# A change to a kernel

A Trainium2 kernel in Tile. Each change is traced through the code before it is run; then its result is given, and at the end why.

## The inputs

From the reference program:

~~~python
D_MODEL = 1024
BATCH = 1
SEQ = 256
DEPTH = 1
CHUNK = 64
N_MEM = 256
N_BRANCH = 4
MIX_W = D_MODEL // 2
CONV_WIDTH = 31
GLA_H = 4
GLA_DK = MIX_W // (2 * GLA_H)
GLA_DV = MIX_W // GLA_H
GLA_LOWRANK = 16
GLA_TAU = 16.0
SB_DH = 64
SB_H = MIX_W // SB_DH
SB_BLOCK = 128
LRU_BLOCKS = 8
LRU_BW = MIX_W // LRU_BLOCKS
LRU_CONV = 4
LRU_C = 8.0
MEM_H = 4
MEM_DH = D_MODEL // MEM_H
N_EXPERTS = 32
TOP_K = 4
MOE_FF = D_MODEL
SWIGLU_LIMIT = 7.0
SWIGLU_ALPHA = 1.702
MOE_BLOCK = 128
LN_EPS = 1e-5
DEEPNORM_ALPHA = (2 * DEPTH) ** 0.25
DEEPNORM_BETA = (8 * DEPTH) ** -0.25
IN_SIZES = (MIX_W, MIX_W,
            GLA_H * GLA_DK, GLA_H * GLA_DK, GLA_H * GLA_DV, GLA_H * GLA_DV, GLA_LOWRANK,
            SB_H * SB_DH, SB_H * SB_DH, SB_H * SB_DH,
            MIX_W, MIX_W,
            N_BRANCH * D_MODEL)
IN_COLS = sum(IN_SIZES)
SPLIT_POINTS = tuple(int(v) for v in np.cumsum(IN_SIZES)[:-1])
kernel_name = "hybrid_streaming_encoder_deepnorm_moe"
~~~

The reference program's inputs, by name, type and shape:

~~~text
x: float32 [1, 256, 1024]
mem: float32 [1, 256, 1024]
ln0_g: float32 [1024]
ln0_b: float32 [1024]
w_in: float32 [1, 1024, 9232]
b_in: float32 [1, 9232]
conv_a_w: float32 [1, 31, 512]
conv_a_b: float32 [1, 512]
ln_a_g: float32 [1, 512]
ln_a_b: float32 [1, 512]
gla_wa2: float32 [1, 16, 256]
gla_ba: float32 [1, 256]
gla_norm_g: float32 [1, 128]
conv_d_w: float32 [1, 4, 512]
conv_d_b: float32 [1, 512]
lru_wa: float32 [1, 8, 64, 64]
lru_ba: float32 [1, 512]
lru_wx: float32 [1, 8, 64, 64]
lru_bx: float32 [1, 512]
lru_lambda: float32 [1, 512]
w_branch: float32 [1, 4, 512, 1024]
w_out: float32 [1, 1024, 1024]
b_out: float32 [1, 1024]
ln1_g: float32 [1, 1024]
ln1_b: float32 [1, 1024]
ca_wq: float32 [1, 1024, 1024]
ca_wk: float32 [1, 1024, 1024]
ca_wv: float32 [1, 1024, 1024]
ca_wo: float32 [1, 1024, 1024]
ln2_g: float32 [1, 1024]
ln2_b: float32 [1, 1024]
router_w: float32 [1, 1024, 32]
router_b: float32 [1, 32]
moe_w1: float32 [1, 32, 1024, 2048]
moe_b1: float32 [1, 32, 2048]
moe_w2: float32 [1, 32, 1024, 1024]
moe_b2: float32 [1, 32, 1024]
ln3_g: float32 [1, 1024]
ln3_b: float32 [1, 1024]
~~~

## The kernel

This version passes the check below. Parts that the changes do not touch are left out, as marked.

~~~python
from contextlib import ExitStack
import concourse.bass as bass
import concourse.tile as tile
from concourse import mybir
from concourse._compat import with_exitstack
F32 = mybir.dt.float32
F32R = mybir.dt.float32r
BF16 = mybir.dt.bfloat16
I32 = mybir.dt.int32
AF = mybir.ActivationFunctionType
ALU = mybir.AluOpType
AX = mybir.AxisListType
ET = mybir.EngineType
PSUM = bass.MemoryType.PSUM
P = 128
D = 1024
T = 256
# ... lines 18 to 26 stand in the diff
LIMIT = 7.0
NEG = -1.0e30
BIG = 1024.0
_COLS = {}
_n = 0
for _name, _w in (("b0", 20), ("b1", 52), ("blr", 1), ("ln0g", 8), ("ln0b", 8), ("caw", 124), ("cab", 4),
                  ("lnag", 4), ("lnab", 4), ("gba", 2), ("gng", 1), ("cdw", 16), ("cdb", 4), ("lba", 4),
                  ("lbx", 4), ("lam", 4), ("ln1g", 8), ("ln1b", 8), ("ln2g", 8), ("ln2b", 8)):
    _COLS[_name] = _n
    _n += _w
NCOL = _n
@with_exitstack
def hybrid_layer_kernel(ctx: ExitStack, tc: tile.TileContext, t, dbg=None):
    nc = tc.nc
    V, A, G, PE, S = nc.vector, nc.scalar, nc.gpsimd, nc.tensor, nc.sync
    ctx.enter_context(tc.manual_schedule())
    def dump(name, ap):
        if dbg and name in dbg:
            S.dma_start(dbg[name], ap)
    xrow = t["x"].rearrange("b (n p) d -> p (b n) d", p=P)
    cp = ctx.enter_context(tc.tile_pool(name="consts", bufs=1))
    slots = {}
    def open_ring(names, **kw):
        pool = ctx.enter_context(tc.tile_pool(name="ring_" + names[0], bufs=1, reuse_waits="tile", **kw))
        slots.update((n, pool) for n in names)
    def slot(where, shape, name, dt=F32):
        return slots[where].tile(shape, dt, tag=where, name=name)
# ... lines 54 to 56 left out
    pax = pre.enter_context(tc.tile_pool(name="pax", bufs=2, space=PSUM, reuse_waits="tile"))
# ... lines 58 to 63 left out
    xt = [xp.tile([P, D], F32, tag="xt", bufs=2, name=f"xt{i}") for i in range(NT)]
    for i in range(NT):
        S.dma_start(xt[i], xrow[:, i, :])
    cols = cp.tile([P, NCOL], F32, name="cols")
    def col(name, j=0, rows=P):
        o = _COLS[name] + j
        return cols[:rows, o:o + 1]
    def bias_col(c):
        return col("b0", c // P) if c < 2560 else col("b1", (c - 2576) // P)
    ident = cp.tile([P, P], F32, name="ident")
    G.memset(ident, 0.0)
    G.affine_select(out=ident, in_=ident, compare_op=ALU.not_equal, fill=1.0, base=0, pattern=[[-1, P]],
                    channel_multiplier=1)
    eps = cp.tile([P, 1], F32, name="eps")
    G.memset(eps, EPS)
    def aggr(pool, st, tag):
        mv = pool.tile([P, 2], F32, tag=tag + "mv", name=tag + "mv", bufs=2)
        V.bn_aggr(mv, st)
        rstd = pool.tile([P, 1], F32, tag=tag + "rs", name=tag + "rs", bufs=2)
        A.activation(rstd, mv[:, 1:2], AF.Sqrt, bias=eps)
# ... lines 84 to 87 left out
    def split(src, hi, lo):
        A.copy(hi, src)
        V.tensor_tensor(lo, src, hi.bitcast(F32), ALU.subtract)
    def mm3(out, wa, xa, ks, first=True, last=True):
        (wh, wl), (xh, xl) = wa, xa
        for i in ks:
            PE.matmul(out, wh(i), xh(i), start=first and i == ks[0], stop=False)
        for i in ks:
            PE.matmul(out, wh(i), xl(i), start=False, stop=False)
        for i in ks:
            PE.matmul(out, wl(i), xh(i), start=False, stop=last and i == ks[-1])
    class Unit:
# ... lines 100 to 102 left out
        def load(self):
            where = "m" if self.i == 2 else f"raw{(self.i - (self.i > 2)) % 2}"
            self.raw = slot(where, [P, self.k * self.c], "w_f")
            S.dma_start(self.raw, self.src)
        def split(self):
            hi = slot(f"hi{self.i % 3}", [P, self.k * self.c], "w_hi", F32R)
            lo = slot(f"lo{self.i % 3}", [P, self.k * self.c], "w_lo", F32R)
            n = self.k * self.c * POOL_PART // 16
            if self.i == 0:
                A.copy(hi[:, :D], self.raw[:, :D])
                V.tensor_copy(hi[:, D:], self.raw[:, D:])
                n = 2 * D
            else:
                A.copy(hi, self.raw)
            if n:
                G.tensor_tensor(lo[:, :n], self.raw[:, :n], hi.bitcast(F32)[:, :n], ALU.subtract)
# ... lines 119 to 123 left out
    def advance():
        for c in sorted(chains, key=lambda c: c is conv[0]):
            if c is conv[0] and heavy:
                heavy.pop()
                continue
            try:
                next(c)
# ... lines 131 to 136 left out
    def prime(nl, ns):
# ... lines 138 to 140 left out
        while st_["split"] < min(ns, len(queue)):
            queue[st_["split"]].split()
            st_["split"] += 1
    def step(n=1):
        for _ in range(n):
# ... lines 146 to 150 left out
            next(r)
            advance()
            for _ in r:
                pass
            st_["done"] += 1
    def cm(ps, j, w, x, k, off=0):
        sl = slice(off + j * P, off + (j + 1) * P)
        mm3(ps[:, j, :], (lambda i: w[0][:, i, sl], lambda i: w[1][:, i, sl]),
            (lambda i: x[0][:, i, :], lambda i: x[1][:, i, :]), range(k))
    def tm(ps, n, w, x, k):
        sl = slice(n * P, (n + 1) * P)
# ... lines 162 to 168 left out
    def to_cm(xn, n, dst, g, b, alloc=None):
        for q in range(2):
            ps = alloc() if alloc else pax.tile([P, 4, P], F32, tag="ax", name="ps_tr")
            for j in range(4):
                k = 4 * q + j
                PE.transpose(ps[:, j, :], xn[:, k * P:(k + 1) * P], ident)
            for j in range(4):
                k = 4 * q + j
                o = dst[:, k, n * P:(n + 1) * P]
                if q:
                    V.tensor_scalar(o, ps[:, j, :], col(g, k), col(b, k), ALU.mult, ALU.add)
                else:
                    A.activation(o, ps[:, j, :], AF.Identity, bias=col(b, k), scale=col(g, k))
# ... lines 182 to 185 left out
    def unit_in(q, f, token_major=False):
# ... lines 187 to 193 left out
        queue.append(Unit(wi[q], KD, 256, run))
# ... lines 195 to 197 left out
    held = {}
# ... lines 199 to 202 left out
    def eva_g(q):
        def f(ps):
            sg = ttile(ap, 512, "a_sg").rearrange("p (b t) -> p b t", b=2)
            for j in range(2):
                c = 2 * q + j
                A.activation(sg[:, j, :], ps[:, j, :], AF.Sigmoid, bias=bias_col(512 + c * P))
                V.scalar_tensor_tensor(u[:, c, 30:286], held["v", q][:, j, :], bias_col(c * P), sg[:, j, :], ALU.add, ALU.mult)
        return f
    def ttile(pool, n, tag, bufs=None, dt=F32):
# ... lines 212 to 250 left out
    G.affine_select(out=ntri, in_=nones, compare_op=ALU.is_ge, fill=0.0, base=0, pattern=[[-1, P]],
                    channel_multiplier=1)
# ... lines 253 to 256 left out
    for j in (0, 2):
        G.affine_select(out=zmask[:, j, :], in_=zmask[:, j, :], compare_op=ALU.is_gt, fill=NEG, base=0,
                        pattern=[[1, P]], channel_multiplier=-1)
    cmaskf = bp.tile([P, P], F32, name="cmaskf")
    G.memset(cmaskf, 1.0)
    G.affine_select(out=cmaskf, in_=cmaskf, compare_op=ALU.is_ge, fill=0.0, base=0, pattern=[[1, P]],
                    channel_multiplier=-1)
# ... lines 264 to 303 left out
    def chain_a():
        sq = b4(ttile(ap, 4 * T, "u", dt=F32))
        ps_m = pax.tile([P, T], F32, tag="ax", name="ps_am")
# ... lines 307 to 312 left out
        ps_m = pax.tile([P, T], F32, tag="ax", name="ps_av")
        for c in range(4):
            PE.matmul(ps_m, ones, sq[:, c, :], start=c == 0, stop=c == 3)
        rs = ttile(ap, T, "a_rs")
# ... lines 317 to 350 left out
    def chain_c():
# ... lines 352 to 354 left out
        for hp in range(5):
            args, sps = [], []
            if hp < 4:
                for par in range(2):
                    rows = slice(par * 64, par * 64 + 64)
# ... lines 360 to 369 left out
            ws = []
# ... lines 371 to 389 left out
                ps = pax.tile([P, T], F32, tag="ax", name="ps_yc")
# ... lines 391 to 410 left out
        ps_l = pax.tile([16, T], F32, tag="ax", name="ps_lr")
# ... lines 412 to 416 left out
        ps_x = pax.tile([P, 2, T], F32, tag="ax", name="ps_ga")
# ... lines 418 to 423 left out
        A.activation(e2, e2, AF.Exp, scale=-1.0)
        A.activation(e2, e2, AF.Ln, bias=1.0)
# ... lines 426 to 431 left out
        A.activation(e1, b16, AF.Exp, scale=1.0 / 16.0)
        A.activation(e2, b16, AF.Exp, scale=-1.0 / 16.0)
        A.activation(e3, e3, AF.Exp, scale=1.0 / 16.0)
# ... lines 435 to 457 left out
    def chain_b():
# ... lines 459 to 462 left out
        for par in range(2):
            ps = pax.tile([P, 4, P], F32, tag="ax", name="ps_st")
            rows = slice(par * 64, (par + 1) * 64)
# ... lines 466 to 475 left out
        ps = pax.tile([P, 4, P], F32, tag="ax", name="ps_ke")
# ... lines 477 to 484 left out
        for c in range(3):
            ps = pax.tile([P, 2, P], F32, tag="ax", name="ps_kv")
            n, rows = c // 2, slice((c % 2) * 64, (c % 2) * 64 + 64)
# ... lines 488 to 498 left out
        for n in range(NT):
            for par in range(2):
                hr = slice(par * 64, par * 64 + 64)
                ps = pax.tile([P, 2, P], F32, tag="ax", name="ps_o")
                for j in range(2):
                    h = 2 * j + par
                    PE.matmul(ps[:, j, :], st[:, n, h, :], vb[:, n, h * P:(h + 1) * P], start=True, stop=False,
                              skip_group_check=True)
# ... lines 507 to 560 left out
    def chain_d():
# ... lines 562 to 571 left out
        A.activation(l_e, l_e, AF.Exp, scale=-1.0)
# ... lines 573 to 591 left out
        for m in range(2):
            for q in range(2):
                ps = psum()
                for j in range(2):
                    c = 2 * q + j
                    for par in range(2):
                        rows = slice(par * 64, (par + 1) * 64)
                        PE.matmul(ps[rows, j, :], lru[rows, m, c, :], xc[rows, c, :], start=True, stop=True,
                                  skip_group_check=True)
# ... lines 601 to 616 left out
        A.activation(th, th, AF.Sqrt, scale=-1.0)
# ... lines 618 to 642 left out
            g = ap.tile([P, 2, T], F32, tag="gate", name="gate", bufs=4)
# ... lines 644 to 647 left out
    def unit_wb(n, hf, first):
# ... lines 649 to 663 left out
        queue.append(Unit(t["w_branch"][2 * n + hf], 4, 512, run))
# ... lines 665 to 679 left out
    for i, n in enumerate((2, 1, 3, 0)):
# ... lines 681 to 696 left out
    chains.append(chain_b0())
# ... lines 698 to 700 left out
    chains.append(conv[0])
    until(7)
    chains.append(chain_c())
    until(16)
    chains.append(chain_d())
    until(18)
    sil_ready.append(1)
    merged = slot("m", [P, KD, T], "merged")
# ... lines 709 to 717 left out
    assert not chains, chains
# ... lines 719 to 722 left out
    p3 = small.enter_context(tc.tile_pool(name="p3", bufs=1, side="right", reuse_waits="tile"))
    def bcast(name):
        o = p3.tile([P, D], F32, tag="bcast", name="bc_" + name, bufs=4)
        S.dma_start(o, t[name].rearrange("(o d) -> o d", o=1).to_broadcast([P, D]))
        return o
    mf = slot("f", [P, KD, T], "memT_f")
    mTh, mTl = (slot(x, [P, KD, T], "memT_" + x, F32R) for x in ("x0", "x1"))
    mx = (mTh, mTl)
    h = slot("h", [P, NT, D], "h")
    st1 = [p3.tile([P, 4, 6], F32, tag="st", bufs=4, name=f"st1{n}") for n in range(NT)]
    def chain_mem():
        S.dma_start(mf, t["memT"])
        S.dma_start(h, xrow)
        g0, b0, bo = bcast("ln0_g"), bcast("ln0_b"), bcast("b_out")
        for q in range(4):
            yield
            yield
            sl = slice(2 * q, 2 * q + 2)
            split(mf[:, sl, :], mTh[:, sl, :], mTl[:, sl, :])
            if q < 2:
                V.tensor_scalar(h[:, q, :], h[:, q, :], *mr0[q], ALU.subtract, ALU.mult)
                G.tensor_tensor(h[:, q, :], h[:, q, :], g0, ALU.mult)
            else:
                G.tensor_tensor(h[:, q - 2, :], h[:, q - 2, :], b0, ALU.add)
        yield
        for n in range(NT):
            yield
            V.scalar_tensor_tensor(h[:, n, :], h[:, n, :], ALPHA, bo, ALU.mult, ALU.add)
    def unit_k(q):
        def run(w):
# ... lines 753 to 756 left out
            A.copy(kT[:, 2 * q:2 * q + 2, :], ps)
        queue.append(Unit(t["ca_wk"][q], KD, 256, run))
    def unit_out(q):
        def run(w):
            sl = slice(q * 256, (q + 1) * 256)
# ... lines 762 to 765 left out
            for n in range(NT):
                V.tensor_tensor(h[:, n, sl], h[:, n, sl], ps[:, n, :], ALU.add)
                V.bn_stats(st1[n][:, q, :], h[:, n, sl])
        queue.append(Unit(t["w_out"][q], KD, 256, run))
    def unit_q(q):
        def run(w):
# ... lines 772 to 775 left out
            A.activation(qT[:, 2 * q:2 * q + 2, :], ps, AF.Copy, scale=0.0625)
            chains.append(chain_att(q))
        queue.append(Unit(t["ca_wq"][q], KD, 256, run))
    def unit_v(q):
        def run(w):
# ... lines 781 to 785 left out
            v_done.append(q)
        queue.append(Unit(t["ca_wv"][q], KD, 256, run))
    def half(ps, n, w, ks, first, last):
        sl = slice(n * P, (n + 1) * P)
        mm3(ps, (lambda i: oT[0][:, i, sl], lambda i: oT[1][:, i, sl]),
            (lambda i: w[0][:, i, :], lambda i: w[1][:, i, :]), ks, first, last)
    def eva_o(q, n, ps):
        sl = slice(q * 256, (q + 1) * 256)
        V.scalar_tensor_tensor(h[:, n, sl], h[:, n, sl], ALPHA, ps, ALU.mult, ALU.add)
        V.bn_stats(st2[n][:, q, :], h[:, n, sl])
    def unit_o(q):
        def run(w):
            ps = [psum()[:, 0, :] for _ in range(NT)]
# ... lines 799 to 805 left out
            elif q == 1:
# ... lines 807 to 811 left out
            elif q == 2:
                w2 = (w, queue[st_["done"] + 1].w)
                pss = (ps, [psum()[:, 0, :] for _ in range(NT)])
                for n in range(NT):
                    for i in range(2):
                        half(pss[i][n], n, w2[i], range(8), True, True)
                        eva_o(2 + i, n, pss[i][n])
# ... lines 819 to 825 left out
        queue.append(Unit(t["ca_wo"][q], KD, 256, run))
    unit_k(0)
    for q in range(4):
        unit_out(q)
    for q in range(1, 4):
        unit_k(q)
    for q in range(4):
        unit_q(q)
    for q in range(4):
        unit_v(q)
    for q in range(4):
        unit_o(q)
    chains.append(chain_a())
    chains.append(chain_mem())
    until(NMIX)
    assert not chains, chains
    dump("merged", merged)
    br.close()
    open_ring(["k", "v", "ah", "al", "e1", "e2", "b"])
    rt = ctx.enter_context(tc.tile_pool(name="routing", bufs=1, reuse_waits="tile"))
    merged_x = (slot("ah", [P, KD, T], "merged_hi", F32R), slot("al", [P, KD, T], "merged_lo", F32R))
    for q in range(4):
        sl = slice(2 * q, 2 * q + 2)
        split(merged[:, sl, :], merged_x[0][:, sl, :], merged_x[1][:, sl, :])
# ... lines 850 to 877 stand in the diff
    b1f = slot("e1", [96, 2 * D], "b1f")
# ... lines 879 to 889 stand in the diff
        G.memset(tri, 1.0)
# ... lines 891 to 904 stand in the diff
        yield
        for rows in (96, 64, 32):
            for q in range(2):
                yield
                sl = slice(q * D, (q + 1) * D)
                A.copy(b1s[:rows, sl], b1f[:rows, sl])
                if rows > 32:
                    V.tensor_tensor(b1f[:rows - 32, sl], b1f[:rows - 32, sl], b1s[:rows - 32, sl], ALU.subtract)
        S.dma_start(b2, t["moe_b2"])
    chains.append(chain_const())
    step(5)
    h1x = (slot("ah", [P, KD, T], "h1T_hi", F32R), slot("al", [P, KD, T], "h1T_lo", F32R))
    hf = slot("f", [P, KD, T], "h1T_f")
    g1, b1 = bcast("ln1_g"), bcast("ln1_b")
    def chain_ln1():
        mr = [aggr(p3, st1[n], "l1") for n in range(NT)]
        for n in range(NT):
            norm(h[:, n, :], *mr[n])
        yield
        to_cm(h[:, 0, :], 0, hf, "ln1g", "ln1b")
        yield
        to_cm(h[:, 1, :], 1, hf, "ln1g", "ln1b")
        for q in range(2):
            sl = slice(4 * q, 4 * q + 4)
            split(hf[:, sl, :], h1x[0][:, sl, :], h1x[1][:, sl, :])
        for n in range(NT):
            G.tensor_tensor(h[:, n, :], h[:, n, :], g1, ALU.mult)
            G.tensor_tensor(h[:, n, :], h[:, n, :], b1, ALU.add)
            dump(f"h1_{n}", h[:, n, :])
    chains.append(chain_ln1())
    step(3)
    qT = slot("m", [P, KD, T], "qT")
    v_done = []
    oT = []
    def chain_att(hd):
        yield
        pr = p3.tile([P, NT, T], F32, tag="pr", name="pr", bufs=4)
        ps = pax.tile([P, NT, T], F32, tag="ax", name="ps_sc")
        for n in range(NT):
            for j in range(2):
                PE.matmul(ps[:, n, :], qT[:, 2 * hd + j, n * P:(n + 1) * P], kT[:, 2 * hd + j, :], start=j == 0, stop=j == 1)
        mx_ = p3.tile([P, NT], F32, tag="mx", name="mx", bufs=2)
        sm = p3.tile([P, NT], F32, tag="sm", name="sm", bufs=2)
        V.tensor_reduce(mx_, ps, AX.X, ALU.max, negate=True)
        for n in range(NT):
            A.activation(pr[:, n, :], ps[:, n, :], AF.Exp, bias=mx_[:, n:n + 1], accum_out=sm[:, n:n + 1])
        V.reciprocal(sm, sm)
        V.tensor_tensor(pr, pr, sm[:, :, None].to_broadcast([P, NT, T]), ALU.mult)
        while hd not in v_done:
            yield
        pt = p3.tile([P, 2, T], F32, tag="pt", name="pt", bufs=2)
        ps = pax.tile([P, 2, T], F32, tag="ax", name="ps_pt")
        for n in range(NT):
            for m in range(2):
                PE.transpose(ps[:, m, n * P:(n + 1) * P], pr[:, n, m * P:(m + 1) * P], ident)
        V.tensor_copy(pt, ps)
        yield
        if not oT:
            oT.extend([slot("ah", [P, KD, T], "oT_hi", F32R), slot("al", [P, KD, T], "oT_lo", F32R)])
        ps = pax.tile([P, 2, T], F32, tag="ax", name="ps_ov")
        for j in range(2):
            for m in range(2):
                PE.matmul(ps[:, j, :], vm[:, m, (2 * hd + j) * P:(2 * hd + j + 1) * P], pt[:, m, :], start=m == 0, stop=m == 1)
        sl = slice(2 * hd, 2 * hd + 2)
        split(ps, oT[0][:, sl, :], oT[1][:, sl, :])
    step(4)
    load_experts(3)
    step(4)
    load_experts(5)
    st2 = [p3.tile([P, 4, 6], F32, tag="st", bufs=4, name=f"st2{n}") for n in range(NT)]
    scr = p3.tile([P, 1], F32, name="scr")
    h2T = [None]
    def ln2_norm(n):
        norm(h[:, n, :], *aggr(p3, st2[n], "l2"))
    def ln2_in(n):
        to_cm(h[:, n, :], n, h2T[0], "ln2g", "ln2b", lambda: psum()[:, :, :].rearrange("p a (b c) -> p (a b) c", c=P))
    step(2)
# ... lines 982 to 994 stand in the diff
        ps = pax.tile([P, NE], F32, tag="ax", name="ps_lg")
        for k in range(KD):
            PE.matmul(ps, h2T[0][:, k, n * P:(n + 1) * P], rw[:, k, :], start=k == 0, stop=k == KD - 1)
        return ps
    def choose(n, ps):
        lg, m8, eq, ceq, nd, ex, sm, m, ng = (r("lg"), r("m8", 8), r("eq"), r("ceq"), r("nd", 4), r("ex"),
                                              r("sum", 1), r("mask"), r("ng", 1))
        V.tensor_tensor(lg, ps, rb, ALU.add)
        dump(f"lg_{n}", lg)
        V.max(m8, lg)
        thr = m8[:, 3:4]
        V.tensor_scalar(eq, lg, thr, None, ALU.is_equal)
        V.tensor_scalar(nd, m8[:, 0:4], thr, None, ALU.is_equal)
        V.tensor_reduce(sm, nd, AX.X, ALU.add)
        yield
        V.tensor_tensor_scan(ceq, ones32, eq, 0.0, ALU.mult, ALU.add)
        V.tensor_scalar(ng, m8[:, 0:1], -1.0, None, ALU.mult)
# ... lines 1012 to 1018 stand in the diff
        if n:
            PE.matmul(ps, onesb, mskb[:, 0, :], start=True, stop=False)
        PE.matmul(ps, tri, mskb[:, n, :], start=n == 0, stop=True)
        V.scalar_tensor_tensor(key[:, n, :], m, -BIG, ps, ALU.mult, ALU.add)
    def gates_of(n, m, ex):
        s2 = r("s2", 1)
        V.scalar_tensor_tensor(ex, ex, 1.0, m, ALU.mult, ALU.mult, accum_out=s2)
        V.reciprocal(s2, s2)
        V.tensor_scalar(gate[:, n, :], ex, s2, None, ALU.mult)
    A.activation(scr, eps, AF.Exp)
    c0 = choose(0, logits(0))
    next(c0)
    ln2_in(1)
    m0, ex0 = next(c0)
    pm4s.close()
    pacc = ctx.enter_context(tc.tile_pool(name="pacc", bufs=1, space=PSUM, side="right", reuse_waits="tile"))
    acc = [[pacc.tile([P, 512], F32, name=f"acc{n}{q}") for q in range(2)] for n in range(NT)]
    def residual(n):
# ... lines 1037 to 1051 stand in the diff
    c1 = choose(1, lg1)
# ... lines 1053 to 1231 stand in the diff
    S.dma_start(g3, t["ln3_g"].rearrange("(o d) -> o d", o=1).to_broadcast([P, D]))
    S.dma_start(b3_, t["ln3_b"].rearrange("(o d) -> o d", o=1).to_broadcast([P, D]))
    orow = t["out"].rearrange("b (n p) d -> p (b n) d", p=P)
    r = slot(next(free), [P, NT, D], "r")
    st = [mp.tile([P, 2, 6], F32, name=f"l3st{n}") for n in range(NT)]
    mr = []
    def sl(q):
        return slice(q * 512, (q + 1) * 512)
    def stats(n, q):
        V.bn_stats(st[n][:, q, :], acc[n][q])
        if q:
            mr.append(aggr(mp, st[n], "l3"))
    def centre(n, q):
        V.scalar_tensor_tensor(r[:, n, sl(q)], acc[n][q], mr[n][0], g3[:, sl(q)], ALU.subtract, ALU.mult)
    def scale(n, q):
        o = r[:, n, sl(q)]
        if q == 0:
            V.scalar_tensor_tensor(o, o, mr[n][1], b3_[:, sl(q)], ALU.mult, ALU.add)
        else:
            A.mul(o, o, mr[n][1])
            G.tensor_tensor(o, o, b3_[:, sl(q)], ALU.add)
    def store(n, q):
        S.dma_start(orow[:, n, sl(q)], r[:, n, sl(q)])
# ... lines 1255 to 1258 left out
    scale(0, 1)
# ... lines 1260 to 1264 left out
    scale(1, 1)
    centre(0, 0)
    scale(0, 0)
# ... lines 1268 to 1270 left out
    scale(1, 0)
    store(1, 0)
def _tiles(np, w, cols):
    k, n = w.shape
    a = w.reshape(k // P, P, n // cols, cols).transpose(2, 1, 0, 3)
    return np.ascontiguousarray(a).reshape(n // cols, P, k // P * cols)
def _layout(inputs):
# ... lines 1278 to 1290 left out
    out = {
# ... lines 1292 to 1300 left out
        "router_w": i["router_w"][0].reshape(KD, P, NE).transpose(1, 0, 2), "router_b": i["router_b"][0],
        "ln0_g": i["ln0_g"], "ln0_b": i["ln0_b"], "b_out": i["b_out"][0],
        "moe_w1": i["moe_w1"][0], "moe_b1": i["moe_b1"][0], "moe_w2": i["moe_w2"][0], "moe_b2": i["moe_b2"][0],
        **{f"ln{l}_{c}": i[f"ln{l}_{c}"][0] for l in (1, 2, 3) for c in "gb"},
    }
    return {k: np.ascontiguousarray(v) for k, v in out.items()}
_OUTS = [("out", (1, T, D), "float32")]
def kernel(**inputs):
# ... lines 1309 to 1313 left out
    for name, a in _layout(inputs).items():
        arrays[f"in_{name}"] = a
        aps[name] = nc.dram_tensor(f"in_{name}", a.shape, mybir.dt.from_np(a.dtype), kind="ExternalInput").ap()
    for name, shape, dtype in _OUTS:
        aps[name] = nc.dram_tensor(name, shape, mybir.dt.from_np(np.dtype(dtype)), kind="ExternalOutput").ap()
# ... lines 1319 to 1322 left out
~~~

## The check

Each version is built for the chip and then run in the instruction-level simulator with its race detector on. The run must end, and the outputs must be finite and agree with the reference within bounds. A version can fail by a data race, a semaphore race, a deadlock, NaN or inf, wrong values, a read of memory that it has not written, or a refusal by the build. The simulator fills memory that was never written with NaN and refuses most reads of bytes that still belong to an earlier tile. Tile gives a tile its slot at its first write; tiles of one tag take their slots in the order in which the code first writes them, while other ready work may be reordered; a deadlock over slots is found when the kernel is built.

## Change 1, to the kernel above

~~~diff
--- before.py
+++ after.py
@@ -18,9 +18,12 @@
 NT = 2
 KD = 8
 NE = 32
-CAP = 64
+CAPS = [128] * 5 + [64] * 11 + [32] * 16
+GROUPS = "ABBABABABABCBSB"
+KINDS = {"A": (128,), "B": (64, 32, 32), "C": (64, 64), "S": (64,)}
+FB = 64
+MORE_AT = 16
 POOL_PART = 5
-JOIN = 4
 EPS = 1e-5
 ALPHA = 2.0 ** 0.25
 GATE_ALPHA = 1.702
@@ -850,28 +853,42 @@
     kT = slot("k", [P, KD, T], "kT")
     vm = slot("v", [P, NT, D], "vm")
     ring = ["e1", "e2", "f", "x0", "x1", "k", "m", "raw0", "raw1", "hi1", "lo1", "hi2", "lo2", "hi0", "lo0", "ah", "al", "b", "n"]
-    ring_order = ring + (ring[:JOIN] + ["v"] + ring[JOIN:]) * (12 * NE // len(ring))
+    ring_order = ring * (12 * NE // len(ring) + 2)
+    free_ranks = {c: [r for r in range(NE) if CAPS[r] == c] for c in set(CAPS)}
+    groups = []
+    for kind in GROUPS:
+        groups.append([(free_ranks[c].pop(0), c) for c in KINDS[kind]])
+    assert not any(free_ranks.values()), free_ranks
+    units = [u for g in groups for u in g]
     stream = []
-    for e in range(NE + 1):
-        if e < NE:
-            stream += [(0, e, k) for k in range(KD)]
-        if e != 1:
-            stream += [(1, max(e - 1, 0), k) for k in range(KD // 2)]
-    w1, w2 = [[] for _ in range(NE)], [[] for _ in range(NE)]
+    for i, (r, _) in enumerate(units + [(None, 0)]):
+        if r is not None:
+            stream += [(0, r, k) for k in range(KD)]
+        if i != 1:
+            stream += [(1, units[max(i - 1, 0)][0], k) for k in range(KD // 2)]
+    w1, w2, index = [[] for _ in range(NE)], [[] for _ in range(NE)], {0: 0}
     loaded = [0]
+    def expert_rows(name, r, rows, e=None):
+        if r == 0:
+            return t[name][0, rows, :]
+        if e is None:
+            if r not in index:
+                index[r] = nc.values_load(order[0:1, r:r + 1], engines=[ET.SP], min_val=0, max_val=NE - 1)
+            e = index[r]
+        return t[name][bass.ds(e, 1), rows, :].rearrange("o p c -> (o p) c")
     def load_experts(n):
         while loaded[0] < min(n, len(stream)):
             where = ring_order[loaded[0]]
-            which, e, k = stream[loaded[0]]
+            which, r, k = stream[loaded[0]]
             loaded[0] += 1
             if which == 0:
                 w = slot(where, [P, 2 * D], "w1")
-                S.dma_start(w, t["moe_w1"][e, k * P:(k + 1) * P, :])
-                w1[e].append(w)
+                S.dma_start(w, expert_rows("moe_w1", r, slice(k * P, (k + 1) * P)))
+                w1[r].append(w)
             else:
                 w = slot(where, [P, 2, D], "w2")
-                S.dma_start(w, t["moe_w2"][e, k * 256:(k + 1) * 256, :].rearrange("(j p) c -> p j c", p=P))
-                w2[e].append(w)
+                S.dma_start(w, expert_rows("moe_w2", r, slice(k * 256, (k + 1) * 256)).rearrange("(j p) c -> p j c", p=P))
+                w2[r].append(w)
     misc = slot("b", [P, 2 * D], "misc")
     rw = misc[:, 0:KD * NE].rearrange("p (k e) -> p k e", k=KD)
     rb = misc[:, KD * NE:(KD + 1) * NE]
@@ -879,11 +896,15 @@
     tri = p3.tile([P, P], BF16, name="tri")
     onesb = p3.tile([P, P], BF16, name="onesb")
     ones32 = p3.tile([P, NE], F32, name="ones32")
-    iota = rt.tile([P, T], F32, name="iota")
+    iota = rt.tile([P, T + FB], F32, name="iota")
     aident = rt.tile([P, P], F32, name="aident")
     b12 = rt.tile([P, 2 * D], BF16, name="b12")
     b1s, b2 = b12[:96], b12[96:].bitcast(F32)
-    sel = rt.tile([96, NE], BF16, name="sel")
+    sel = rt.tile([P, NE], BF16, name="sel")
+    self_ = p3.tile([P, NE], F32, name="selF")
+    tie = p3.tile([P, NE + 1], F32, name="tie")
+    ecol = p3.tile([P, 2], BF16, name="ecol")
+    caps = p3.tile([1, NE], F32, name="caps")
     def chain_const():
         S.dma_start(rw, t["router_w"])
         S.dma_start(rb, t["router_b"].rearrange("(o d) -> o d", o=1).to_broadcast([P, NE]))
@@ -891,14 +912,22 @@
         G.affine_select(out=tri, in_=tri, compare_op=ALU.is_gt, fill=0.0, base=0, pattern=[[1, P]], channel_multiplier=-1)
         G.memset(onesb, 1.0)
         G.memset(ones32, 1.0)
-        G.iota(iota, pattern=[[1, T]], base=-int(BIG), channel_multiplier=0, allow_small_or_imprecise_dtypes=True)
+        G.iota(iota, pattern=[[1, T + FB]], base=-int(BIG), channel_multiplier=0, allow_small_or_imprecise_dtypes=True)
         G.memset(aident, 0.0)
         G.affine_select(out=aident, in_=aident, compare_op=ALU.not_equal, fill=ALPHA, base=0, pattern=[[-1, P]],
                         channel_multiplier=1)
-        G.memset(sel, 0.0)
-        for j in range(3):
-            G.affine_select(out=sel, in_=sel, compare_op=ALU.not_equal, fill=1.0, base=-32 * j, pattern=[[-1, NE]],
-                            channel_multiplier=1)
+        G.iota(tie[:, :NE], pattern=[[-1, NE]], base=NE - 1, channel_multiplier=0, allow_small_or_imprecise_dtypes=True)
+        G.iota(tie[:, NE:], pattern=[[0, 1]], base=NE - 1, channel_multiplier=-1, allow_small_or_imprecise_dtypes=True)
+        G.iota(ecol[:, 0:1], pattern=[[0, 1]], base=0, channel_multiplier=1, allow_small_or_imprecise_dtypes=True)
+        for j in range(4):
+            rows = slice(32 * j, 32 * j + 32)
+            if j:
+                G.tensor_scalar(tie[rows, NE:], tie[rows, NE:], float(32 * j), None, ALU.add)
+            G.memset(tie[32 * j:32 * j + 1, NE:], BIG * BIG)
+        G.memset(tie[:, 0:1], BIG * BIG)
+        for c in sorted(set(CAPS)):
+            ranks = [r for r in range(NE) if CAPS[r] == c]
+            G.memset(caps[:, ranks[0]:ranks[-1] + 1], float(c))
         for j in range(3):
             S.dma_start(b1f[32 * j:32 * j + 32, :], t["moe_b1"])
         yield
@@ -982,13 +1011,17 @@
     assert not chains, chains
     h2T[0] = slot("v", [P, KD, T], "h2T")
     A.activation(scr, eps, AF.Sqrt)
-    load_experts(len(ring) - 2)
+    load_experts(12)
     step(2)
     ln2_norm(1)
-    gate = rt.tile([P, NT, NE], F32, name="gate")
-    key = rt.tile([P, NT, NE], F32, name="key")
-    mskb = p3.tile([P, NT, NE], BF16, name="mskb")
-    cnt = rt.tile([1, NE], I32, name="cnt")
+    gate = p3.tile([P, NT, NE], F32, name="gate")
+    key = p3.tile([P, NT, NE], F32, name="key")
+    mskb4 = p3.tile([P, NT, 4 * NE], BF16, name="mskb")
+    mskb = mskb4[:, :, :NE]
+    order = rt.tile([1, 2 * NE + 1], I32, name="order")
+    kg = rt.tile([P, 2, NT, NE], F32, name="kg")
+    kgT = rt.tile([P, 2 * T], F32, name="kgT")[96:]
+    gT = kgT[:, T:]
     def r(nm, w=NE):
         return p3.tile([P, w], F32, tag="r_" + nm, name="r_" + nm, bufs=2)
     def logits(n):
@@ -1012,7 +1045,7 @@
         V.scalar_tensor_tensor(eq, ceq, sm, eq, ALU.is_le, ALU.mult)
         A.activation(ex, lg, AF.Exp, bias=ng)
         V.scalar_tensor_tensor(m, lg, thr, eq, ALU.is_gt, ALU.add)
-        V.tensor_copy(mskb[:, n, :], m)
+        V.tensor_copy(mskb4[:, n, :].rearrange("p (j e) -> p j e", j=4), m[:, None, :].to_broadcast([P, 4, NE]))
         yield m, ex
     def place(n, m):
         ps = pax.tile([P, NE], F32, tag="ax", name="ps_pos")
@@ -1037,15 +1070,32 @@
         for k in range(KD):
             PE.matmul(acc[n][k // 4][:, k % 4 * P:(k % 4 + 1) * P], h2T[0][:, k, n * P:(n + 1) * P], aident,
                       start=k % 4 == 0, stop=False, skip_group_check=True)
-    def onehot(sg, e0, blk):
-        ne = sg.shape[2]
+    def onehot(sg, key, group):
         for n in range(NT):
-            V.tensor_tensor(sg[:, n], iota[:, None, blk * CAP:(blk + 1) * CAP].to_broadcast([P, ne, CAP]),
-                            key[:, n, e0:e0 + ne, None].to_broadcast([P, ne, CAP]), ALU.is_equal)
-            yield
-        yield
-    sg0 = rt.tile([P, NT, 2, CAP], F32, tag="sg2", name="sg2")
-    one0 = onehot(sg0, 0, 0)
+            c0 = 0
+            for cap in sorted({c for _, c in group}, reverse=True):
+                rs = [r for r, c in group if c == cap]
+                w = len(rs) * cap
+                V.tensor_tensor(sg[:, n, c0:c0 + w].rearrange("p (e s) -> p e s", s=cap),
+                                iota[:, None, :cap].to_broadcast([P, len(rs), cap]),
+                                key[:, n, rs[0]:rs[-1] + 1, None].to_broadcast([P, len(rs), cap]), ALU.is_equal)
+                c0 += w
+            yield
+        yield
+    def gather_mm(pss, sg, w):
+        for k in range(KD):
+            for n in range(NT):
+                PE.matmul(pss[k // 4][:, k % 4 * w:(k % 4 + 1) * w], h[:, n, k * P:(k + 1) * P], sg[:, n, :w],
+                          start=n == 0 and k % 4 == 0, stop=n == NT - 1, skip_group_check=True)
+    def gather_out(pss, xg, w):
+        for k in range(KD):
+            o, ps = xg[:, k, :w], pss[k // 4][:, k % 4 * w:(k % 4 + 1) * w]
+            if k < 4:
+                A.activation(o, ps, AF.Identity, bias=col("ln2b", k), scale=col("ln2g", k))
+            else:
+                V.tensor_scalar(o, ps, col("ln2g", k), col("ln2b", k), ALU.mult, ALU.add)
+    sg0 = rt.tile([P, NT, P], F32, tag="sg2", name="sg2")
+    one0 = onehot(sg0, key, groups[0])
     lg1 = logits(1)
     place(0, m0)
     residual(0)
@@ -1053,179 +1103,238 @@
     next(c1)
     next(one0)
     m1, ex1 = next(c1)
+    krow = p3.tile([P, NE + 1], F32, name="krow")
+    rank = p3.tile([P, 1], F32, name="rank")
+    ps = pax.tile([P, NE + 1], F32, tag="ax", name="ps_cnt")
+    for n in range(NT):
+        PE.matmul(ps[:, :NE], onesb, mskb[:, n, :], start=n == 0, stop=n == NT - 1)
+    for n in range(NT):
+        PE.matmul(ps[:, NE:], mskb4[:, n, :], onesb[:, 0:1], start=n == 0, stop=n == NT - 1)
     place(1, m1)
-    ps = pax.tile([P, NE], F32, tag="ax", name="ps_cnt")
-    for n in range(NT):
-        PE.matmul(ps, onesb, mskb[:, n, :], start=n == 0, stop=n == NT - 1)
+    V.scalar_tensor_tensor(krow, ps, float(NE), tie, ALU.mult, ALU.add)
+    V.tensor_copy(ecol[:, 1:2], ps[:, NE:])
+    V.scalar_tensor_tensor(self_, krow[:, :NE], krow[:, NE:], ones32, ALU.is_gt, ALU.mult, accum_out=rank)
+    V.tensor_scalar(sel, iota[:, :NE], BIG, rank, ALU.add, ALU.is_equal)
+    ps = pax.tile([P, 2 * NE], F32, tag="ax", name="ps_ord")
+    for i in range(2):
+        PE.matmul(ps[0:1, i * NE:(i + 1) * NE], ecol[0:32, i:i + 1], sel[0:32, :], start=True, stop=True)
     next(one0)
-    V.tensor_copy(cnt, ps[0:1, :])
-    dump("cnt", cnt)
+    V.tensor_copy(order[:, :2 * NE], ps[0:1, :])
+    load_experts(len(ring) - 1)
+    dump("order", order)
+    over = p3.tile([1, NE], F32, name="over")
+    novr = p3.tile([1, 1], F32, name="novr")
+    V.scalar_tensor_tensor(over, ps[0:1, NE:], 1.0, caps, ALU.mult, ALU.is_gt, accum_out=novr)
+    V.tensor_copy(order[:, 2 * NE:], novr)
+    V.tensor_copy(self_, sel)
+    gather_mm(acc[1], sg0, P)
     gates_of(0, m0, ex0)
     gates_of(1, m1, ex1)
     A.activation(scr, eps, AF.Sigmoid)
-    gT = rt.tile([P, T], F32, name="gT")[96:]
+    ps = pax.tile([P, 2 * T], F32, tag="ax", name="ps_kgT")[96:]
+    for i, a in enumerate((key, gate)):
+        for n in range(NT):
+            PE.matmul(ps[:, i * T + n * P:i * T + (n + 1) * P], a[:, n, :], ident, start=True, stop=True)
+    V.tensor_copy(kgT, ps)
+    ps = pax.tile([P, 2, NT, NE], F32, tag="ax", name="ps_kg")
+    for i in range(2):
+        for n in range(NT):
+            PE.matmul(ps[:, i, n, :], kgT[:, i * T + n * P:i * T + (n + 1) * P], self_[96:, :], start=True, stop=True)
+    V.tensor_copy(kg, ps)
+    key, gate = kg[:, 0], kg[:, 1]
     def bias2(n):
         for q in range(2):
             PE.matmul(acc[n][q], gT[:, n * P:(n + 1) * P], b2[:, q * 512:(q + 1) * 512], start=False, stop=False,
                       skip_group_check=True)
-    def gates_t():
-        dump("gate", gate)
-        ps = one_bank([P, T], "ps_gT")[96:]
-        for n in range(NT):
-            PE.matmul(ps[:, n * P:(n + 1) * P], gate[:, n, :], ident, start=True, stop=True)
-        V.tensor_copy(gT, ps)
     small.close()
     pre.close()
     open_ring(["n"], side="right")
     mp = ctx.enter_context(tc.tile_pool(name="moe", bufs=1, side="right", reuse_waits="tile"))
-    xg = mp.tile([P, KD, 2, CAP], F32, name="xg")
+    xg = mp.tile([P, KD, P], F32, name="xg")
     ph = ctx.enter_context(tc.tile_pool(name="ph", bufs=1, space=PSUM, reuse_waits="tile"))
     py = ctx.enter_context(tc.tile_pool(name="py", bufs=2, space=PSUM, reuse_waits="tile"))
-    def gather(e0, blk, xg, sg=None):
-        ne = xg.shape[2]
-        if sg is None:
-            sg = mp.tile([P, NT, ne, CAP], F32, tag="sc", name="sg1")
-            list(onehot(sg, e0, blk))
-        if ne > 1 and e0 == 0:
-            pss = acc[1]
-        else:
-            ps = ph.tile([P, 2, 512], F32, tag="h", name="ps_g")
-            pss = [ps[:, i, :] for i in range(2)]
-        w = ne * CAP
-        ps_k = [ps[:, c * w:(c + 1) * w] for ps in pss for c in range(4)]
-        for k, ps in enumerate(ps_k):
-            for n in range(NT):
-                PE.matmul(ps, h[:, n, k * P:(k + 1) * P], sg[:, n].rearrange("p e s -> p (e s)"),
-                          start=n == 0 and k % 4 == 0, stop=n == NT - 1, skip_group_check=True)
-        yield
-        for k, ps in enumerate(ps_k):
-            o = xg[:, k].rearrange("p e s -> p (e s)")
-            if k < 4:
-                A.activation(o, ps, AF.Identity, bias=col("ln2b", k), scale=col("ln2g", k))
-            else:
-                V.tensor_scalar(o, ps, col("ln2g", k), col("ln2b", k), ALU.mult, ALU.add)
     def one_bank(shape, name):
         return py.tile(shape, F32, tag="y", name=name)
-    def up(e, xg, hp_):
-        for m in range(2):
-            for i in range(2):
+    def two_banks(name):
+        ps = ph.tile([P, 2, 512], F32, tag="h", name=name)
+        return [ps[:, i, :] for i in range(2)]
+    gather_out(acc[1], xg, P)
+    def up_out(cap, hp_, m, i):
+        if cap == 128:
+            return hp_[2 * i + m]
+        if cap == 64:
+            return hp_[m][i * 64:i * 64 + 64, :]
+        return hp_[0][(2 * m + i) * 32:(2 * m + i) * 32 + 32, :]
+    def up(r, cap, x, weight, hp_=None):
+        if hp_ is None:
+            hp_ = [one_bank([P, 512], "ps_h") for _ in range(2)] if cap == 128 else []
+            hp_ += two_banks("ps_h")
+        mi = [(m, i) for m in range(2) for i in range(2)]
+        for m, i in mi:
+            c = (2 * m + i) * 512
+            PE.matmul(up_out(cap, hp_, m, i), sel[:96, r:r + 1].to_broadcast([96, cap]), b1s[:, c:c + 512],
+                      start=True, stop=False, skip_group_check=True)
+        for k in range(KD):
+            w = weight(k)
+            for m, i in mi:
                 c = (2 * m + i) * 512
-                PE.matmul(hp_[m][i * 64:i * 64 + 64, :], sel[:, e:e + 1].to_broadcast([96, CAP]), b1s[:, c:c + 512],
-                          start=True, stop=False, skip_group_check=True)
+                PE.matmul(up_out(cap, hp_, m, i), x[:, k, :], w[:, c:c + 512], start=False, stop=k == KD - 1,
+                          skip_group_check=True)
+        return hp_
+    def swiglu(cap, hp_, act):
+        for i in range(2 if cap == 128 else 1):
+            rows = slice(0, 128 if cap > 32 else 64)
+            g, sg = act[rows, i * 512:(i + 1) * 512], mp.tile([P, 512], F32, tag="sg", name="sg")[rows]
+            hg, hl = hp_[2 * i][rows, :], hp_[2 * i + 1] if cap > 32 else hp_[0][64:, :]
+            V.tensor_scalar(g, hg, LIMIT, None, ALU.min)
+            A.activation(sg, g, AF.Sigmoid, scale=GATE_ALPHA)
+            if cap > 32:
+                lin = hl
+            else:
+                lin = mp.tile([P, 512], F32, tag="lin", name="lin")[rows]
+            V.tensor_scalar(lin, hl, LIMIT, -LIMIT, ALU.min, ALU.max)
+            V.scalar_tensor_tensor(g, lin, 1.0, g, ALU.add, ALU.mult)
+            V.tensor_tensor(g, g, sg, ALU.mult)
+    def transpose_act(cap, act, at):
+        rows = 128 if cap > 32 else 64
+        for i in range(2 if cap == 128 else 1):
+            ps = one_bank([P, 4, rows], "ps_at")
+            for j in range(4):
+                PE.transpose(ps[:, j, :], act[:rows, i * 512 + j * P:i * 512 + (j + 1) * P], ident[:rows, :rows])
+            if cap == 128:
+                V.tensor_copy(at[:, 4 * i:4 * i + 4, :], ps)
+            else:
+                V.tensor_copy(at.rearrange("p (i j) s -> p j i s", i=2), ps.rearrange("p j (i s) -> p j i s", i=2))
+        return at
+    def at_tile(cap, tag):
+        return mp.tile([P, KD * (P if tag == "at" else FB)], F32, tag=tag, name=tag)[:, :KD * cap].rearrange("p (k s) -> p k s", k=KD)
+    def scatter(r, cap, off, tag):
+        m = 1 if cap == 128 else 2
+        sg = mp.tile([P, NT, P], F32, tag="sc", name="sc")[:, :, :m * cap]
+        for n in range(NT):
+            V.tensor_scalar(sg[:, n].rearrange("p (a s) -> p a s", a=m), iota[:, None, off:off + cap].to_broadcast([P, m, cap]),
+                            key[:, n, r:r + 1], gate[:, n, r:r + 1], ALU.is_equal, ALU.mult)
+        ps = one_bank([P, NT, P], "ps_sc")[:m * cap]
+        for n in range(NT):
+            PE.transpose(ps[:, n, :], sg[:, n], ident)
+        o = mp.tile([P, NT, P], F32, tag=tag, name=tag)[:m * cap]
+        A.copy(o, ps)
+        return o
+    def down(cap, at, weight, tag="y"):
+        ps = [one_bank([P, 512], "ps_y") for _ in range(2 if cap == 128 else 1)]
         for k in range(KD):
-            for m in range(2):
-                for i in range(2):
-                    c = (2 * m + i) * 512
-                    PE.matmul(hp_[m][i * 64:i * 64 + 64, :], xg[:, k, e % xg.shape[2], :], w1[e][k][:, c:c + 512],
-                              start=False, stop=k == KD - 1, skip_group_check=True)
-    def swiglu(hp_, g):
-        sg = mp.tile([P, 512], F32, tag="sg", name="sg")
-        V.tensor_scalar(g, hp_[0], LIMIT, None, ALU.min)
-        A.activation(sg, g, AF.Sigmoid, scale=GATE_ALPHA)
-        V.tensor_scalar(hp_[1], hp_[1], LIMIT, -LIMIT, ALU.min, ALU.max)
-        V.scalar_tensor_tensor(g, hp_[1], 1.0, g, ALU.add, ALU.mult)
-        V.tensor_tensor(g, g, sg, ALU.mult)
-    def transpose_act(act, tag):
-        ps = py.tile([P, 4, 2, CAP], F32, tag="y", name="ps_at")
-        for j in range(4):
-            PE.transpose(ps[:, j].rearrange("p i s -> p (i s)"), act[:, j * P:(j + 1) * P], ident)
-        at = mp.tile([P, 4, 2, CAP], F32, tag=tag, name=tag)
-        V.tensor_copy(at, ps)
-        return at
-    def scatter(e, blk, tag):
-        sg = mp.tile([P, NT, 2, CAP], F32, tag="sc", name="sc")
+            w = weight(k // 2)[:, k % 2, :]
+            for q in range(2):
+                if cap == 128:
+                    o = ps[q]
+                elif cap == 64:
+                    o = ps[0][q * 64:q * 64 + 64, :]
+                else:
+                    o = ps[0][(2 * (k % 2) + q) * 32:(2 * (k % 2) + q) * 32 + 32, :]
+                PE.matmul(o, at[:, k, :], w[:, q * 512:(q + 1) * 512], start=k < (2 if cap == 32 else 1),
+                          stop=k >= KD - (2 if cap == 32 else 1), skip_group_check=True)
+        y = mp.tile([P, D if tag == "y" else 512], F32, tag=tag, name=tag)
+        if cap == 128:
+            A.copy(y[:, :512], ps[0])
+            V.tensor_copy(y[:, 512:], ps[1])
+        elif cap == 64:
+            A.copy(y[:, :512], ps[0])
+        else:
+            A.copy(y[:64, :512], ps[0][:64, :])
+            V.tensor_tensor(y[:64, :512], y[:64, :512], ps[0][64:, :], ALU.add)
+        return y
+    def combine(cap, y, sc, last=False):
         for n in range(NT):
-            V.tensor_scalar(sg[:, n], iota[:, None, blk * CAP:(blk + 1) * CAP].to_broadcast([P, 2, CAP]),
-                            key[:, n, e:e + 1], gate[:, n, e:e + 1], ALU.is_equal, ALU.mult)
-        yield
-        ps = py.tile([P, NT, P], F32, tag="y", name="ps_sc")
-        for n in range(NT):
-            PE.transpose(ps[:, n, :], sg[:, n].rearrange("p a s -> p (a s)"), ident)
-        o = mp.tile([P, NT, P], F32, tag=tag, name=tag)
-        A.copy(o, ps)
-        yield o
-    def down(e, at, y=None):
-        ps = py.tile([P, 512], F32, tag="y", name="ps_y")
-        for k in range(KD):
             for q in range(2):
-                PE.matmul(ps[q * 64:q * 64 + 64, :], at[:, k % 4, k // 4, :], w2[e][k // 2][:, k % 2, q * 512:(q + 1) * 512],
-                          start=k == 0, stop=k == KD - 1, skip_group_check=True)
-        if y is None:
-            y = mp.tile([P, 512], F32, tag="y", name="y")
-        A.copy(y, ps)
-        return y
-    def combine(y, sc, ns=range(NT), last=False):
-        for n in ns:
-            for q in range(2):
-                rows = slice(q * 64, q * 64 + 64)
-                PE.matmul(acc[n][q], sc[rows, n, :], y[rows, :], start=False, stop=last, skip_group_check=True)
-    engines = [ET.PE, ET.Activation, ET.DVE]
-    NB = T // CAP
-    act0 = mp.tile([P, 512], F32, name="act0")
-    acts = [[mp.tile([P, 512], F32, name=f"act{b}{i}") for b in range(1, NB)] for i in range(2)]
-    def overflow_up(e, b, n_e):
-        with tc.If(n_e > b * CAP, preferred_fallthrough_block=False):
-            if b + 1 < NB:
-                overflow_up(e, b + 1, n_e)
-            xo = mp.tile([P, KD, 1, CAP], F32, tag="ao", name="xo")
-            list(gather(e, b, xo))
-            ho = [one_bank([P, 512], "ps_ho") for _ in range(2)]
-            up(e, xo, ho)
-            swiglu(ho, acts[e % 2][b - 1])
-    def overflow_down(e, b, n_e):
-        with tc.If(n_e > b * CAP, preferred_fallthrough_block=False):
-            if b + 1 < NB:
-                overflow_down(e, b + 1, n_e)
-            act = acts[e % 2][b - 1]
-            so = scatter(e, b, "to")
-            next(so)
-            at = transpose_act(act, "ao")
-            so = next(so)
-            combine(down(e, at, act), so)
-    g0 = gather(0, 0, xg, sg0)
-    next(g0)
-    n_e = [None] * NE
-    at = None
+                if cap == 128:
+                    a, b = sc[:, n, :], y[:, q * 512:(q + 1) * 512]
+                else:
+                    rows = slice(q * cap, q * cap + cap)
+                    a, b = sc[rows, n, :], y[rows, :512]
+                PE.matmul(acc[n][q], a, b, start=False, stop=last, skip_group_check=True)
+    act0 = mp.tile([P, D], F32, name="act0")
+    def more_tokens():
+        some = [ET.PE, ET.Activation, ET.DVE, ET.SP]
+        n_over = nc.values_load(order[0:1, 2 * NE:], engines=some, min_val=0, max_val=NE)
+        with tc.If(n_over > 0, preferred_fallthrough_block=False):
+            for r in range(NE):
+                n_r = nc.values_load(order[0:1, NE + r:NE + r + 1], engines=some, min_val=0, max_val=T)
+                with tc.If(n_r > CAPS[r], preferred_fallthrough_block=False):
+                    e = nc.values_load(order[0:1, r:r + 1], engines=[ET.Activation], min_val=0, max_val=NE - 1) if r else None
+                    def weight1(k):
+                        w = slot("v", [P, 2 * D], "w1")
+                        A.dma_start(w, expert_rows("moe_w1", r, slice(k * P, (k + 1) * P), e))
+                        return w
+                    def weight2(k):
+                        w = slot("v", [P, 2, D], "w2")
+                        A.dma_start(w, expert_rows("moe_w2", r, slice(k * 256, (k + 1) * 256), e).rearrange("(j p) c -> p j c", p=P))
+                        return w
+                    for off in range(CAPS[r], T, FB):
+                        sg = mp.tile([P, NT, P], F32, tag="sc", name="sg1")
+                        for n in range(NT):
+                            V.tensor_tensor(sg[:, n, :FB], iota[:, off:off + FB], key[:, n, r:r + 1].to_broadcast([P, FB]),
+                                            ALU.is_equal)
+                        pss = two_banks("ps_g")
+                        gather_mm(pss, sg, FB)
+                        xo = at_tile(FB, "ao")
+                        gather_out(pss, xo, FB)
+                        ho = up(r, FB, xo, weight1, [one_bank([P, 512], "ps_ho") for _ in range(2)])
+                        act = mp.tile([P, 512], F32, tag="yo", name="yo")
+                        swiglu(FB, ho, act)
+                        so = scatter(r, FB, off, "to")
+                        at = transpose_act(FB, act, at_tile(FB, "ao"))
+                        ws = {}
+                        def weight2_once(k):
+                            if k not in ws:
+                                ws[k] = weight2(k)
+                            return ws[k]
+                        combine(FB, down(FB, at, weight2_once, "yo"), so)
+    at = y = None
     eps3 = mp.tile([P, 1], F32, name="eps3")
-    for e in range(NE + 1):
-        load_experts(12 * (e + 2) + 12)
-        if e % 2 and e + 1 < NE:
-            sg2 = rt.tile([P, NT, 2, CAP], F32, tag="sg2", name="sg2")
-            list(onehot(sg2, e + 1, 0))
-        if e < NE:
-            n_e[e] = nc.values_load(cnt[0:1, e:e + 1], engines=engines, min_val=0, max_val=T)
-            overflow_up(e, 1, n_e[e])
-            if e == 0:
-                list(g0)
-                gates_t()
-            h2 = ph.tile([P, 2, 512], F32, tag="h", name="ps_h")
-            hp_ = [h2[:, m, :] for m in range(2)]
-            up(e, xg, hp_)
-        if e != 1:
-            d = max(e - 1, 0)
-            _, sc = scatter(d, 0, "ta")
-        if e < NE:
-            swiglu(hp_, act0)
-        if e == 0:
+    firsts, place_in = {}, {}
+    for gi, g in enumerate(groups):
+        c0 = 0
+        for r, c in g:
+            place_in[r] = slice(c0, c0 + c)
+            c0 += c
+        firsts[g[-1][0]] = gi + 1
+    for i in range(NE + 1):
+        r, cap = units[i] if i < NE else (None, 0)
+        pr, pcap = units[i - 1] if i else (None, 0)
+        load_experts(min(12 * i + 36, 12 * MORE_AT + 8 + len(ring)) if i <= MORE_AT else 12 * i + 36)
+        nxt = groups[firsts[r]] if r is not None and firsts.get(r, len(groups)) < len(groups) else None
+        if nxt:
+            sg2 = rt.tile([P, NT, P], F32, tag="sg2", name="sg2")
+            list(onehot(sg2, key, nxt))
+        if i and cap == 128:
+            sc = scatter(pr, pcap, 0, "ta")
+        if i < NE:
+            hp_ = up(r, cap, xg[:, :, place_in[r]], w1[r].__getitem__)
+        if i and cap != 128:
+            sc = scatter(pr, pcap, 0, "ta")
+        if i < NE:
+            swiglu(cap, hp_, act0)
+        if i > 1:
+            y = down(pcap, at, w2[pr].__getitem__)
+        if i == NE:
+            A.activation(eps3, eps, AF.Sqrt)
+        if i == 0:
             residual(1)
-            at = transpose_act(act0, "at")
-            y = down(0, at)
-            overflow_down(0, 1, n_e[0])
-            continue
-        if e > 1:
-            y = down(e - 1, at)
-            overflow_down(e - 1, 1, n_e[e - 1])
-        if e == NE:
-            A.activation(eps3, eps, AF.Sqrt)
+        if nxt:
+            pss = two_banks("ps_g")
+            w = sum(c for _, c in nxt)
+            gather_mm(pss, sg2, w)
+            gather_out(pss, xg, w)
+        if i < NE:
+            at = transpose_act(cap, act0, at_tile(cap, "at"))
+        if i == 0:
+            y = down(cap, at, w2[r].__getitem__)
         else:
-            if e == 1:
-                combine(y, sc, [0])
-            if e % 2 and e + 1 < NE:
-                list(gather(e + 1, 0, xg, sg2))
-            at = transpose_act(act0, "at")
-        combine(y, sc, [1] if e == 1 else range(NT), e == NE)
-        if e in range(NE - 8, NE - 8 + NT):
-            bias2(e - NE + 8)
+            combine(pcap, y, sc, i == NE)
+        if i in range(NE - 8, NE - 8 + NT):
+            bias2(i - NE + 8)
+        if i == MORE_AT:
+            more_tokens()
     free = iter(ring_order[len(stream):])
     g3 = slot(next(free), [P, D], "g3")
     b3_ = slot(next(free), [P, D], "b3")
~~~

### Trace

1. Hunks in order.
   - Constants: `CAPS`, `GROUPS`, `KINDS`, `FB`, `MORE_AT`; `JOIN` goes.
   - Stream: experts go by rank, the ring loses "v", and DMA addresses come from registers read out of `order`.
   - Constants in p3 and rt: longer `iota`, `sel` of 128 rows, `self_`, `tie`, `ecol`, `caps`.
   - Router: early load cut to 12, `mskb4`, `kg`, `kgT`.
   - `onehot`, `gather_mm`, `gather_out`.
   - Ranking: tiles of pax tag "ax", `order`, the permuted key and gate.
   - Expert loop: `up`, `swiglu`, `transpose_act`, `scatter`, `down`, `combine` for caps 128, 64 and 32; overflow collected in `more_tokens`.

2. Counts. "ABBABABABABCBSB" has 5 A, 8 B, 1 C, 1 S. Cap 128: 5. Cap 64: 8+2+1 = 11. Cap 32: 16. These match `CAPS`, so `assert not any(free_ranks.values())` holds. Units: A is unit 0, B 1-3, B 4-6, A 7, ..., C 23-24, B 25-27, S 28, B 29-31: 32 in all. The first A pops rank 0. Within a group ranks of one cap are consecutive, so `key[:, n, rs[0]:rs[-1] + 1, None]` takes just those.

3. Stream positions. i=0 gives w1 and w2 of unit 0 (0-11); i=1 gives w1 of unit 1 (12-19); i=2 gives w1 of unit 2 (20-27) and w2 of unit 1 (28-31). In general iteration i needs positions below 12i+8, and `12 * i + 36` covers it. The total is 384; `ring_order` has 19*22 = 418. The last entries start at 384 mod 19 = 4: "x1", "k", "m", all existing slots.

4. Does a load wait for something that cannot happen before `tc.If`? Up to i=16 the limit is min(12i+36, 192+8+19 = 219). Position 218 reuses the slot of 199, the last w2 of unit 15, which `down` reads in i=16 before `more_tokens()`. The SP queue can therefore drain before its branch. After it, i=17 loads to 240. No cycle.

5. Early loads. `load_experts(12)` touches rank 0 only, and `if r == 0: return t[name][0, rows, :]` needs no register. `load_experts(len(ring) - 1)` covers positions 12-17 (rank 5) and comes after `V.tensor_copy(order[:, :2 * NE], ps[0:1, :])`. Position 17 is "b", holding `misc`: `rw` was last read by `logits(1)` and `rb` by the first `next(c1)`, both earlier. Position 18, "n", waits for its `open_ring`. "v" holds `h2T` until `residual(1)` at i=0; the next writers are in `more_tokens`.

6. Is the ranking a permutation with expert 0 first? `krow[p,e]` = 32*count + 31-e; column 32 holds the same for expert p mod 32, because `tie` gets 31-p plus 32j on quadrant j. `mskb4` repeats the mask four times, so `PE.matmul(ps[:, NE:], mskb4[:, n, :], onesb[:, 0:1]...)` gives 128 rows of counts. Expert 0 has 2^20 on both sides; 2^20+8192 is exact in fp32. `is_gt` summed gives rank 0 for expert 0 and distinct ranks for the rest. `sel` compares iota+1024 with rank: column r is one where the rank matches. All of `tie` is written before the read.

7. `accum_out` with `ALU.is_gt` as second op: is it a sum? `gates_of` uses mult/mult and treats its accumulator as a sum, so the second op is not the reducer there. `rank` uses mult. `over` relies on the same accumulation and only needs nonzero when some count exceeds its cap.

8. `ecol` is BF16: expert ids to 31 and counts to 256 are exact. `ps_ord` takes K=32 at partition 0, writing partition 0, both halves written. `order` column 64 is written separately from `novr`, before any read of it.

9. pax has two slots. First-write order near here: ps_lg(1), ps_pos(0), ps_cnt, ps_pos(1), ps_ord, ps_kgT, ps_kg. ps_cnt follows ps_pos(0), read by `place(0, m0)`. ps_ord follows ps_pos(1), read by `place(1, m1)`, emitted earlier. ps_kg follows ps_ord, read by `order` and `over`. In ps_cnt the second group's start clears bits after the first group has ended; the Trainium skill's PSUM page says only bits go, not data, so the counts survive.

10. Permutation. ps_kgT fills partitions 96-127, 512 fp32 columns, one bank. `kgT[...]` and `self_[96:, :]` both start at partition 96, K=32. Products with 1.0 and 0.0 keep keys exact. `self_` is overwritten with `sel` after its last use as scratch. `gT = kgT[:, T:]` stays in expert order, as `b2` needs. `place` and `gates_of` run before `key, gate = kg[:, 0], kg[:, 1]`; `one0` was bound to the old key, where rank 0 is expert 0.

11. Python names: `r` is set by the stream loop, redefined by `def r`, and reassigned in the expert loop only after `gates_of`. This closes.

12. First gather: `gather_mm(acc[1], sg0, P)` fills 4*128 columns of two banks; bits cleared at k%4==0 make the others overwrite. `gather_out(acc[1], xg, P)` precedes `residual(1)`, which restarts those banks.

13. PSUM pools: acc 4, ph 2, py 2, eight banks. Cap 128 takes all four of ph and py. There `scatter` runs before `up`, and its bank is released by `A.copy(o, ps)`. Then `swiglu` releases the banks before `down` and `ps_g`. Waits follow program order on PE, V and A: no cycle.

14. Cap 64: `hp_[m]`, rows i*64. Cap 32: rows (2m+i)*32; gate in 0-63, linear in 64-127; `lin` is moved to rows 0-63. The conditional in `hg, hl =` binds to `hl` only. `transpose_act` gives k=4i+j for all caps, matching FF rows. Cap 32 `down` uses quadrants 2(k%2)+q with starts at k=0 and 1, one per quadrant; the zero region is per quadrant, so partial sums survive. `y[:64]` plus `ps[0][64:, :]` joins them, with one PSUM input.

15. `combine` reads only written parts: `y[:, :512]` for cap 64 and rows 0-63 for 32. Row tiles differ by q, but so do acc banks. Does `bias2` at row 96 collide after `combine`? At i=24 and 25 the previous units are 23 and 24, cap 64. The skill reports a collision for row tiles of one tiling mode; here a 64-row tile precedes a 32-row one, as the e=24 and 25 combines with CAP 64 did. No new pairing arises.

16. xg is rewritten only when `firsts` names the group's last unit, after its `up`. `at` is read by `down` before the next `transpose_act`; for i=0 at once, and `if i > 1` skips the repeat.

17. Overflow: `range(CAPS[r], T, FB)` for 32 ends at 224+64 = 288 < 320. Each "v" weight is loaded on the ACT queue after the previous one's matmuls; ACT and V have already issued their halves of `gather_out`, so beyond those PE's matmul for k waits only for its DMA. `ho` takes both py banks and `swiglu` frees them before `scatter`. The registers used by `A.dma_start` are loaded for Activation.

18. Space: mp in KiB was xg 4, sg 2, at 2, ao 2, sc 1, ta 1, to 1, y 2, act0 2, acts 12 = 29; it is now xg 4, act0 4, sg 2, lin 2, at 4, ao 2, sc 1, ta 1, to 1, y 4, yo 2 = 27. rt and p3 grow by one or two KiB each; their total cannot be formed.

19. No fault was found. The riskiest new access is the register-addressed weight load on SP, closed by the write of `order` before `load_experts(len(ring) - 1)` and by the 219 limit before the branch. Residual risk is p3 space and the builder's treatment of the nested branches. The forecast is a pass.

Verdict before the run: it passes the check (chance of passing: 77 in 100).

### Result

The version passed the check. It also gave the right result on a Trainium2 chip.

## Why change 1 passed

A near version deadlocked:

~~~text
DeadlockException: Deadlock detected!
Tile w1_7249 (needed by I-7250, InstDMACopy from kernel.py::885) is waiting for a slot of tag 'lo1' of pool 'ring_m' (bufs=1); all of that tag's slots are held by w1_6954.
If the tiles on a line above must be live at the same time, raise bufs= for their tag or give some of them another tag.
  line 1427, in kernel: with tile.TileContext(nc) as tc:
~~~

From that version to this one:

~~~diff
--- before.py
+++ after.py
@@ -23,4 +23,5 @@
 KINDS = {"A": (128,), "B": (64, 32, 32), "C": (64, 64), "S": (64,)}
 FB = 64
+MORE_AT = 16
 POOL_PART = 5
 EPS = 1e-5
@@ -1301,5 +1302,5 @@
         r, cap = units[i] if i < NE else (None, 0)
         pr, pcap = units[i - 1] if i else (None, 0)
-        load_experts(12 * i + 36)
+        load_experts(min(12 * i + 36, 12 * MORE_AT + 8 + len(ring)) if i <= MORE_AT else 12 * i + 36)
         nxt = groups[firsts[r]] if r is not None and firsts.get(r, len(groups)) < len(groups) else None
         if nxt:
@@ -1333,5 +1334,5 @@
         if i in range(NE - 8, NE - 8 + NT):
             bias2(i - NE + 8)
-        if i == NE // 2:
+        if i == MORE_AT:
             more_tokens()
     free = iter(ring_order[len(stream):])
~~~

The place most easily broken is SP's prefetch across the overflow branch. `more_tokens()` puts a `tc.If` on SP at the end of i=16. A weight load issued before it must get its slot from work that also precedes it.

By then the matmuls have read stream positions 0-199: w1 of unit 16 is 188-195, w2 of unit 15 is 196-199. A ring of 19 can therefore be refilled up to position 218. `12 * MORE_AT + 8 + len(ring)` is 192+8+19 = 219 loads, positions 0-218.

The near version's `load_experts(12 * i + 36)` asked for 228. Position 219 is the last w1 tile of unit 18. 219 mod 19 = 10, which is "lo1", and its holder is position 200, the first w1 tile of unit 17, read only in i=17, beyond the branch. The message agrees: a w1 tile waits for 'lo1' of 'ring_m', held by another w1 tile. `MORE_AT` equals `NE // 2`, so the `min(...)` is what cures it. The rule follows from the code and from Tile scheduling an `If` block as one unit, whose instructions do not interleave with those outside it; the message confirms the slot.

The trace in hindsight. Step 4 decided it: the limit 219, and position 218 freed by `down` in i=16. The near version's deadlock confirms that bound.

Step 3: "In general iteration i needs positions below 12i+8" fails at i=0, which needs 12, as its own 0-11 shows; `12 * i + 36` still covers it.

Step 15: "No new pairing arises" is false: `rows = slice(q * cap, q * cap + cap)` puts rows 64-127 (cap 64) and rows 32-63 (cap 32) into the same `acc[n][1]`, a new pair of row tiles.

Step 18 admits that its total cannot be formed; the build settles the space doubt. The chip run gave the right result, though it does not show that every row-tile pairing is safe.

To carry over. When a prefetch over a ring of single slots runs ahead of a conditional that also occupies the loading engine, count the last tile read before the conditional and check that no earlier load needs a slot freed only after it.
